# A change to a kernel

A Trainium2 kernel in raw Bass. Each change is traced through the code before it is run; then its result is given, and at the end why.

## The inputs

From the reference program:

~~~python
D_MODEL = 1024
BATCH = 1
SEQ = 256
DEPTH = 1
DEC_BATCH = 1
DEC_SEQ = 1024
PAST_LEN = 256
GRID_W = 64
NA_HEADS = 8
NA_HEAD_DIM = D_MODEL // 16
NA_WIDTH = NA_HEADS * NA_HEAD_DIM
NA_KH = 8
NA_KW = 16
POOL_WINDOWS = (2, 4, 8, 16)
POOL_GROUPS = 4
POOL_WIDTH = D_MODEL // 4
POOL_GROUP_DIM = POOL_WIDTH // POOL_GROUPS
CONV_WIDTH = D_MODEL // 4
CONV_K = 31
N_BRANCH = 3
N_IN = 3 * NA_WIDTH + POOL_WIDTH + 2 * CONV_WIDTH + N_BRANCH * D_MODEL
FFN_HIDDEN = ((8 * D_MODEL + 3 * 256 - 1) // (3 * 256)) * 256
N_MOD = 6
EPS = 1e-6
NEG_INF = -1e30
kernel_name = "hybrid_na_pool_conv_prefix_dit_step"
_drawn_inputs = setup_inputs
def setup_inputs(seed: int = 0) -> dict:
    key = jax.random.key(seed)
    ks = jax.random.split(key, 32)
    def nrm(k, shape, scale):
        return scale * jax.random.normal(k, shape, jnp.float32)
    D = D_MODEL
    kv_shape = (DEC_BATCH, DEPTH, PAST_LEN, NA_HEADS, NA_HEAD_DIM)
    return {
        "x_prompt": nrm(ks[0], (BATCH, SEQ, D), 1.0),
        "x_sample": nrm(ks[1], (DEC_BATCH, DEC_SEQ, D), 1.0),
        "cache_k": nrm(ks[2], kv_shape, 1.0),
        "cache_v": nrm(ks[3], kv_shape, 1.0),
        "c": nrm(ks[4], (DEC_BATCH, D), 1.0),
        "c_ctx": nrm(ks[5], (D,), 1.0),
        "w_mod": nrm(ks[6], (DEPTH, D, N_MOD * D), 0.5 * D ** -0.5),
        "b_mod": nrm(ks[7], (DEPTH, N_MOD * D), 0.02),
        "norm1_g": 1.0 + nrm(ks[8], (DEPTH, D), 0.05),
        "norm2_g": 1.0 + nrm(ks[9], (DEPTH, D), 0.05),
        "w_in": nrm(ks[10], (DEPTH, D, N_IN), D ** -0.5),
        "b_gate": nrm(ks[11], (DEPTH, N_BRANCH * D), 0.02),
        "rpb": nrm(ks[12], (DEPTH, NA_HEADS, 2 * NA_KH - 1, 2 * NA_KW - 1), 0.1),
        "w_oa": nrm(ks[13], (DEPTH, NA_WIDTH, D), NA_WIDTH ** -0.5),
        "w_pool": nrm(ks[14], (DEPTH, POOL_GROUPS, POOL_GROUP_DIM, POOL_GROUP_DIM), POOL_GROUP_DIM ** -0.5),
        "pool_scale": 1.0 + nrm(ks[15], (DEPTH, POOL_WIDTH), 0.05),
        "w_ob": nrm(ks[16], (DEPTH, POOL_WIDTH, D), POOL_WIDTH ** -0.5),
        "w_dw": nrm(ks[17], (DEPTH, CONV_K, CONV_WIDTH), CONV_K ** -0.5),
        "b_dw": nrm(ks[18], (DEPTH, CONV_WIDTH), 0.02),
        "conv_norm_g": 1.0 + nrm(ks[19], (DEPTH, CONV_WIDTH), 0.05),
        "conv_norm_b": nrm(ks[20], (DEPTH, CONV_WIDTH), 0.02),
        "w_oc": nrm(ks[21], (DEPTH, CONV_WIDTH, D), CONV_WIDTH ** -0.5),
        "w_out": nrm(ks[22], (DEPTH, D, D), D ** -0.5),
        "w_gu": nrm(ks[23], (DEPTH, D, 2 * FFN_HIDDEN), D ** -0.5),
        "w_down": nrm(ks[24], (DEPTH, FFN_HIDDEN, D), FFN_HIDDEN ** -0.5),
        "final_g": 1.0 + nrm(ks[25], (D,), 0.05),
    }
def setup_inputs(seed=0):
    import zlib
    import numpy as np
    out = dict(_drawn_inputs(seed))
    spreads = {}
    factors = {'cache_k': 6.071,
     'cache_v': 5.044,
     'norm2_g': 3.706,
     'b_gate': 8.0,
     'rpb': 64.0,
     'pool_scale': 7.856,
     'b_dw': 8.0,
     'conv_norm_g': 8.0,
     'conv_norm_b': 33.991}
    for name, (base, spread) in spreads.items():
        noise = np.random.default_rng([zlib.crc32(name.encode()), seed]).standard_normal(out[name].shape)
        drawn = base * np.exp(spread * noise) if base else spread * noise
        out[name] = __import__('jax').numpy.asarray(drawn.astype(out[name].dtype))
    for name, factor in factors.items():
        out[name] = (out[name] * factor).astype(out[name].dtype)
    return out
~~~

## The kernel

This version passes the check below. Parts that the changes do not touch are left out, as marked.

~~~python
import collections
from contextlib import ExitStack
import numpy as np
import concourse.bass as bass
from concourse import mybir
F32 = mybir.dt.float32
FR = mybir.dt.float32r
ACT = mybir.ActivationFunctionType
ALU = mybir.AluOpType
AX = mybir.AxisListType.X
P = 128
D = 1024
KD = D // P
# ... lines 14 to 19 left out
KH, KW, GW = 8, 16, 64
# ... lines 21 to 23 left out
HALF = CONV_K // 2
# ... lines 25 to 43 left out
TROWS, TCOLS = 8, 16
# ... lines 45 to 55 left out
def mod_bias(g, a, b, source, done):
    bm = g.cols[:, OFF["b_mod"] + a * KD:OFF["b_mod"] + b * KD]
    g.nc.vector.tensor_tensor(g.mod[:, a * KD:b * KD, :], source.rearrange("p (m j) -> p m j", j=2),
                              bm.rearrange("p (m j) -> p m j", j=1).broadcast_to([P, (b - a) * KD, 2]), ALU.add).then_inc(done, 1)
def mod_gain(g, n, gain, part, done):
    gv = g.cols[:, OFF[gain]:OFF[gain] + KD].rearrange("p (m j) -> p m j", j=1).broadcast_to([P, KD, 2])
    g.nc.vector.scalar_tensor_tensor(g.gain[:, n, :, :], g.mod[:, part * KD:(part + 1) * KD, :], 1.0, gv,
                                     ALU.add, ALU.mult).then_inc(done, 1)
class Pipe:
    def __init__(self, g, ctx):
        nc = g.nc
        sb = lambda name, shape, dt=F32: ctx.enter_context(nc.sbuf_tensor(name, shape, dt))
# ... lines 68 to 80 left out
RING = 4
X_GROUPS = ((0, 1), (1, 2), (2, 4), (4, 6), (6, 8), (8, 10))
MOD_AT = {(2, 2): (0,), (3, 0): (1,), (3, 1): (2,), (4, 0): (3,), (4, 1): (4,), (5, 0): (5,), (13, 2): (6,),
# ... lines 84 to 103 left out
def products(nc, out, wh, wl, ah, al, k, cols, first, last):
    for part, (w, a) in enumerate(((wh, ah), (wh, al), (wl, ah))):
        mm = nc.tensor.matmul(out, w, a[:, k, cols[0]:cols[1]], start=(first and part == 0), stop=(last and part == 2))
# ... lines 107 to 113 left out
def front_engines(g, W, held):
    nc = g.nc
    with ExitStack() as ctx:
# ... lines 117 to 120 left out
        sb = lambda name, shape, dt=F32: ctx.enter_context(nc.sbuf_tensor(name, shape, dt))
# ... lines 122 to 128 left out
        at = 0
# ... lines 130 to 155 left out
        mod_acc = sb("mod_acc", [P, 2, 2, 2 * P])
# ... lines 157 to 171 left out
        ck_turned, ck_out = sem("ck_turned"), sem("ck_out")
        pool_step, pooled = sem("pool_step"), sem("pooled")
        conv_step, conv_summed, sq_summed = sem("conv_step"), sem("conv_tiles_summed"), sem("ln_sq_summed")
        sq_ready, ln_step, silu_ready = sem("ln_sq"), sem("ln_step"), sem("ln_silu")
        turned, tok_ready = sem("kv_turned"), sem("kv_token_major")
        stored = (sem("evac_stored0"), sem("evac_stored1"))
        tok_stored, ck_stored, branch_stored = g.tok_stored, sem("ck_stored"), sem("mixer_branches_stored")
        mod_in = (sem("late_wmod_in0"), sem("late_wmod_in1"))
        acc_step, mod_used, mod_out, mod_step = sem("mod_acc_step"), sem("mod_acc_used"), sem("late_mod_out"), sem("late_mod_step")
        wv = g.d["w_in"].rearrange("(k p) n -> p k n", p=P)
        v_windows = g.v_windows.rearrange("(w t e c) n -> w e c t n", w=len(COL0), t=LAT // P, e=2)
        wmv = g.d["w_mod"].rearrange("(k p) n -> p k n", p=P)
# ... lines 184 to 190 stand in the diff
        RB_TILES = ((0, 4), (4, 8), (8, 10))
        rows = g.ps_all[:, 4:8, :].rearrange("p b n -> p (b n)")
        mod_cols = g.ps_all[:, 4, 0:8 * KD]
        SPLIT = (3, 5)
        PAIRS = [(c, f) for c in range(3) for f in range(KD)]
        flip = g.ps_all[:, 4:6, :]
        def token_pieces(a, b):
            return [(a, b, 0 if b <= LAT else 1)]
        def after(n):
            return (d_free if by_vector(JOBS[n]) else a_free), freed(n)
        def copied(u):
            n = JOB["unit", u, 2]
# ... lines 203 to 211 left out
        def sync(sp):
# ... lines 213 to 256 left out
            sp.dma_start(g.ident[:, :], g.d["ident"]).then_inc(const_in, 16)
# ... lines 258 to 326 left out
        def tensor(pe):
            def bank(n):
                if n >= RING:
                    pe.wait_ge(*after(n - RING))
                return g.ps_all[:, n % RING, :]
            def unit_chunk(u, c):
# ... lines 333 to 338 left out
                for k in range(KD):
                    w = slice(k * P, (k + 1) * P)
                    if u == 0 and c == 0:
                        pe.wait_ge(ah_ready, k + 1)
                        nc.tensor.matmul(out[:, 0:b - a], hi[:, w], g.AH[:, k, a:b], start=(k == 0), stop=False)
                        nc.tensor.matmul(out[:, 0:b - a], lo[:, w], g.AH[:, k, a:b], start=False, stop=False)
                        pe.wait_ge(al_ready, k + 1)
                        mm = nc.tensor.matmul(out[:, 0:b - a], hi[:, w], g.AL[:, k, a:b], start=False, stop=(k == KD - 1))
                        continue
                    if u == 0:
                        pe.wait_ge(al_ready, c * KD + k + 1)
                    mm = products(nc, out[:, 0:b - a], hi[:, w], lo[:, w], g.AH, g.AL, k, (a, b), k == 0, k == KD - 1)
# ... lines 351 to 361 stand in the diff
                    n = JOB[kind, 0, c]
                    out = bank(n)
                    for _, c0, w, tok in [p for p in PIECES if p[0] == c]:
                        at = padded(tok, 0, ctx_at)
                        mm = nc.tensor.matmul(out[:, c0:c0 + w], g.ones[:, :], x[:, at:at + w], start=True, stop=True)
                    mm.then_inc(done, 1)
            def pool_products():
                pe.wait_ge(wp_in, 64)
                for t in range(2):
                    pe.wait_ge(pooled, t + 1)
                    for c in range(3):
                        out = bank(JOB["pool", t, c])
# ... lines 374 to 377 left out
            def turn(u, parts):
# ... lines 379 to 381 left out
                if u >= U_K:
# ... lines 383 to 386 left out
                    for t in range(2):
                        mm = nc.tensor.transpose(flip[:, at % 2, t * P:(t + 1) * P], evac[:, u % 2, LAT + t * P:LAT + (t + 1) * P], g.ident[:, :])
                    mm.then_inc(turned, 1)
                    return
                for part in parts:
# ... lines 392 to 394 left out
                    for t in range(a, b):
                        mm = nc.tensor.transpose(flip[:, (at + part) % 2, (t - a) * P:(t - a + 1) * P], evac[:, u % 2, t * P:(t + 1) * P], g.ident[:, :])
                    mm.then_inc(turned, 1)
            def turn_cached_k():
                pe.wait_ge(ck_in, 16)
                for hp in range(4):
                    for t in range(2):
                        mm = nc.tensor.transpose(flip[:, hp // 2, (hp % 2) * 256 + t * P:(hp % 2) * 256 + (t + 1) * P],
                                                 cached_k[:, t, hp * P:(hp + 1) * P], g.ident[:, :])
                mm.then_inc(ck_turned, 1)
            def turn_rows(n):
                pe.wait_ge(x_in[n], 16)
                for t in range(*X_GROUPS[n]):
                    for h in range(2):
# ... lines 409 to 411 left out
                        for f in range(4):
                            mm = nc.tensor.transpose(banks[:, m % 2, f * P:(f + 1) * P], x_rows[:, t, (4 * h + f) * P:(4 * h + f + 1) * P], g.ident[:, :])
                        mm.then_inc(x_turned, 1)
            def turn_ctx(t):
                pe.wait_ge(x_in[len(X_GROUPS) - 1], 16)
                for h in range(2):
# ... lines 418 to 424 left out
                    for f in range(4):
                        mm = nc.tensor.transpose(g.ps_all[:, ctx_banks[m], f * P:(f + 1) * P], x_ctx[:, t, (4 * h + f) * P:(4 * h + f + 1) * P], g.ident[:, :])
# ... lines 427 to 446 left out
            def spread_rstd(c):
# ... lines 448 to 451 left out
                for t in range(a, b):
                    pe.wait_ge(diag_ready, t + 1)
                    mm = nc.tensor.matmul(RB[c][:, (t - a) * P:(t - a + 1) * P], g.ones[:, :], diag[:, t, :], start=True, stop=True)
# ... lines 455 to 458 left out
            def turn_modulation():
                for m in range(2 * KD):
                    if m % 4 == 0:
                        pe.wait_ge(*(rows_out_act, m // 8 + 1) if m // 4 % 2 == 0 else (rows_out_dve, m // 8 + 1))
                    mm = nc.tensor.transpose(mod_cols[:, 4 * m:4 * m + 4], mod_rows[0:4, m * P:(m + 1) * P], g.ident[0:4, 0:4])
# ... lines 464 to 497 left out
            for u in range(2, MIX):
                if u == 2:
                    turn_cached_k()
                for c in range(3):
# ... lines 502 to 509 left out
                    for n in MOD_AT.get((u, c), ()):
# ... lines 511 to 516 left out
        def scalar(act):
            def split(u):
# ... lines 519 to 523 left out
                nc.scalar.activation(w_slot(u)[0], W.raw[:, :], ACT.Copy).then_inc(W.hi_ready, 1)
            def evacuate(u, c):
                n = JOB["unit", u, c]
                a, b = CHUNKS[c]
                ps = g.ps_all[:, n % RING, :]
# ... lines 529 to 533 left out
                elif u in (4, 5):
                    for _, c0, w, tok in [p for p in PIECES if p[0] == c]:
                        at = padded(tok, 8, PCTX)
                        last = nc.scalar.activation(ppad[:, u - 4, at:at + w], ps[:, c0:c0 + w], ACT.Copy)
                    last.then_inc(a_free, 1)
                else:
# ... lines 540 to 544 left out
                    nc.scalar.activation(evac[:, u % 2, a:b], ps[:, 0:b - a], ACT.Copy).then_inc(a_free, 1)
            def token_major(u, parts):
                at = turns(u)
                if u >= U_K:
                    if 0 not in parts:
                        return
                    act.wait_ge(turned, at + 1)
                    act.wait_ge(tok_stored, stored_tokens(u))
                    nc.scalar.activation(kt_ctx[:, :, :], flip[:, at % 2, 0:256].rearrange("p (t n) -> p t n", t=2), ACT.Copy).then_inc(tok_ready, 1)
                    return
                for part in parts:
                    a, b = V_PARTS[part]
                    act.wait_ge(turned, at + part + 1)
# ... lines 558 to 563 stand in the diff
                    nc.scalar.activation(cached_kT[:, 2 * h:2 * h + 2, :], flip[:, h, :].rearrange("p (a t) -> p a t", a=2), ACT.Copy).then_inc(ck_out, 1)
            def upper(n):
                c, f = PAIRS[n]
                a, b = CHUNKS[c]
                if n % 2 == 0:
                    act.wait_ge(t_ready, n // 2 + 1)
                else:
                    act.wait_ge(mod1, 3)
                    act.wait_ge(xn_ready, n + 1)
                    if n >= 3:
                        act.wait_ge(al_ready, n - 2)
                    for p, q, j in token_pieces(a, b):
                        last = nc.scalar.activation(normed[:, n % 3, p - a:q - a], xn[:, f, p:q], ACT.Identity,
                                                    bias=g.mod[:, f, j:j + 1], scale=g.gain[:, 0, f, j:j + 1])
                    last.then_inc(act_scaled, 1)
                    act.wait_ge(act_scaled, n // 2 + 1)
                nc.scalar.activation(g.AH[:, f, a:b], normed[:, n % 3, 0:b - a], ACT.Copy).then_inc(ah_ready, 1)
# ... lines 581 to 584 left out
            nc.scalar.activation(c_stack[:, :, 0:2], g.cs[:, :].rearrange("p (k j) -> p k j", j=2), ACT.Copy).then_inc(stack_hi, 1)
            act.wait_ge(ones_ready, 1)
            nc.scalar.activation(tok[:, 1, 0:1], g.eps[:, 0:1], ACT.Sqrt).then_inc(table_ready, 1)
            def square_tile(t):
# ... lines 589 to 591 left out
                nc.scalar.activation(normed[:, :, :].rearrange("p b n -> p (b n)")[:, 0:D], src, ACT.Square,
                                     accum_out=tok[:, 0, t:t + 1]).then_inc(sq_done, 1)
            def lower_columns(t):
                act.wait_ge(x_turned, 2 * t + 2)
                nc.scalar.activation(XT[:, 4:8, t * P:(t + 1) * P], banks[:, 1, :].rearrange("p (f n) -> p f n", n=P), ACT.Copy).then_inc(xt_act, 1)
# ... lines 597 to 610 left out
            def wmod_upper(k):
# ... lines 612 to 615 left out
                for half in range(2):
                    nc.scalar.activation(wm_hi[:, s, half * D:(half + 1) * D], w_early[:, k % 4, half * D:(half + 1) * D], ACT.Copy).then_inc(wm_split, 1)
            def ctx_columns(t):
                for h in range(2):
                    m = 2 * t + h
                    act.wait_ge(ctx_turned, m + 1)
                    nc.scalar.activation(XT[:, 4 * h:4 * h + 4, LAT + t * P:LAT + (t + 1) * P], g.ps_all[:, ctx_banks[m], :].rearrange("p (f n) -> p f n", n=P),
                                         ACT.Copy).then_inc(xt_ctx_ready, 1)
# ... lines 624 to 637 left out
            for q in (0, 2):
                act.wait_ge(row_ready, q + 1)
                nc.scalar.activation(mod_rows[0:4, q * 512:(q + 1) * 512], rows[0:4, q * 512:(q + 1) * 512], ACT.Copy).then_inc(rows_out_act, 1)
# ... lines 641 to 647 left out
            split(2)
            evacuate(0, 1)
            evacuate(0, 2)
            for u in range(MIX):
                if u == 2:
                    cached_k_out()
                if u == 4:
                    act.wait_ge(zeroed, 3)
                if u == U_V:
                    act.wait_ge(spilled, 16)
                for c in range(3):
                    if u not in (0, 1, 3):
# ... lines 660 to 665 stand in the diff
                    act.wait_ge(d_free, freed(JOB["mean", 0, 2]))
                    for t, x in enumerate((sig, square)):
                        for a, b, at in ((0, LAT, 0), (LAT, T, CCTX)):
                            last = nc.scalar.activation(x[:, a:b], conv[:, t, at:at + b - a], ACT.Square)
                        last.then_inc(sq_ready, 1)
                if u == U_VAR:
                    for c in range(3):
                        n = JOB["var", 0, c]
                        a, b = CHUNKS[c]
                        act.wait_ge(done, n + 1)
                        nc.scalar.activation(sig[:, a:b], g.ps_all[:, n % RING, 0:b - a], ACT.Sqrt, bias=g.eps[:, 0:1], scale=1.0 / CW).then_inc(a_free, 1)
                if u == U_POOL:
                    for t in range(2):
                        for c in range(3):
                            n = JOB["pool", t, c]
                            a, b = CHUNKS[c]
                            act.wait_ge(done, n + 1)
                            nc.scalar.activation(ppad[:, t, a:b], g.ps_all[:, n % RING, 0:b - a], ACT.Copy,
                                                 scale=g.cols[:, OFF["pool_scale"] + t:OFF["pool_scale"] + t + 1]).then_inc(a_free, 1)
                    split(u + 2)
                if u == 15:
                    for t in range(2):
                        act.wait_ge(ln_step, 1 + 2 * (t + 1))
                        for n, at in ((LAT, 0), (CTX, CCTX)):
                            x = conv[:, t, at:at + n]
# ... lines 691 to 697 stand in the diff
                hi, lo = w_slot(u)
                nc.vector.tensor_tensor(lo, W.raw[:, :], hi.bitcast(F32), ALU.subtract).then_inc(W.lo_ready, 1)
            def modulation(n):
                b = n % 2
                dve.wait_ge(mod_in[b], 16 * (n // 2 + 1))
                if n >= 2:
                    dve.wait_ge(mod_used, n - 1)
                for k in range(KD):
                    for j in range(2):
                        w, c, acc = w_mod_sb[:, b, k * 2 * P:(k + 1) * 2 * P], g.cs[:, 2 * k + j:2 * k + j + 1], mod_acc[:, b, j, :]
                        if k == 0:
                            nc.vector.tensor_scalar(acc, w, c, None, ALU.mult).then_inc(acc_step, 1)
# ... lines 710 to 712 left out
            def glu_out(t, c):
# ... lines 714 to 716 left out
                for _, c0, w, tok in [p for p in PIECES if p[0] == c]:
                    at = padded(tok, HALF, HALF + LAT + HALF)
                    last = nc.vector.tensor_tensor(glu[:, t, at:at + w], g.ps_all[:, n % RING, c0:c0 + w], sig[:, tok:tok + w], ALU.mult)
                last.then_inc(d_free, 1)
            def taps(first, last):
                wd, bd = OFF["w_dw"], OFF["b_dw"]
                for k in range(first, min(last, CONV_K)):
# ... lines 724 to 749 left out
            def centre():
                for c in range(3):
                    n = JOB["mean", 0, c]
                    dve.wait_ge(done, n + 1)
                    for t in range(2):
                        for _, c0, w, tok in [p for p in PIECES if p[0] == c]:
                            at = padded(tok, 0, CCTX)
                            last = nc.vector.scalar_tensor_tensor(conv[:, t, at:at + w], g.ps_all[:, n % RING, c0:c0 + w], -1.0 / CW, conv[:, t, at:at + w], ALU.mult, ALU.add)
                    last.then_inc(d_free, 1)
            def normalise():
                dve.wait_ge(a_free, freed(JOB["var", 0, 2]))
                nc.vector.reciprocal(sig[:, :], sig[:, :]).then_inc(ln_step, 1)
                dve.wait_ge(ln_step, 1)
                for t in range(2):
# ... lines 764 to 770 stand in the diff
                dve.wait_ge(mod_step, 1)
                mod_gain(g, 1, "norm2_g", 4, mod_step)
            def scaled(n):
                c, f = PAIRS[n]
                a, b = CHUNKS[c]
                dve.wait_ge(xn_ready, n + 1)
                if n >= 3:
                    dve.wait_ge(al_ready, n - 2)
                for p, q, j in token_pieces(a, b):
                    last = nc.vector.tensor_scalar(normed[:, n % 3, p - a:q - a], xn[:, f, p:q], g.gain[:, 0, f, j:j + 1],
                                                   g.mod[:, f, j:j + 1], ALU.mult, ALU.add)
                last.then_inc(t_ready, 1)
# ... lines 783 to 787 left out
            nc.vector.memset(g.ones[:, :], 1.0)
            nc.vector.memset(g.eps[:, :], EPS).then_inc(ones_ready, 1)
            def columns(first, last):
                for t in range(first, last):
                    dve.wait_ge(x_turned, 2 * t + 1)
                    nc.vector.tensor_copy(XT[:, 0:4, t * P:(t + 1) * P], banks[:, 0, :].rearrange("p (f n) -> p f n", n=P)).then_inc(xt_ready, 1)
            def diagonals(c):
# ... lines 795 to 798 left out
                for t in range(a, b):
                    nc.vector.tensor_scalar(diag[:, t, :], g.ident[:, :], tok[:, 0, t:t + 1], None, ALU.mult).then_inc(diag_ready, 1)
# ... lines 801 to 806 left out
            def normed_rows(c, first, last):
# ... lines 808 to 814 left out
                for f in range(first, last):
# ... lines 816 to 835 left out
            nc.vector.tensor_tensor(g.mod[:, 0:2 * KD, :], both[:, :, 0, :], g.cols[:, OFF["b_mod"]:OFF["b_mod"] + 2 * KD].rearrange("p (m j) -> p m j", j=1).broadcast_to([P, 2 * KD, 2]),
                                    ALU.add).then_inc(mod1, 1)
            dve.wait_ge(mod1, 1)
            nc.vector.tensor_tensor(g.mod[:, 0:2 * KD, :], g.mod[:, 0:2 * KD, :], both[:, :, 1, :], ALU.add).then_inc(mod1, 1)
# ... lines 840 to 892 left out
        def gpsimd(pool):
# ... lines 894 to 896 left out
            for a in (0, HALF + LAT, CB - HALF):
                last = nc.gpsimd.memset(glu[:, :, a:a + HALF], 0.0)
            last.then_inc(zeroed, 1)
# ... lines 900 to 912 left out
def window_start(row):
    return min(max(row - KH // 2, 0), ROWS - KH)
# ... lines 915 to 943 left out
def attention_engines(g, G, sem, front):
# ... lines 945 to 947 left out
    with ExitStack() as ctx:
        sb = lambda name, shape, dt=F32: ctx.enter_context(nc.sbuf_tensor(name, shape, dt))
# ... lines 950 to 963 left out
        psG = g.ps_all[:, 0:2, :]
        psS_local, psS_past = g.ps_all[:, 3, 0:LOCAL], g.ps_all[:, 4, 0:PAST]
        psT = g.ps_all[:, 5:7, :].rearrange("p b n -> p (b n)")
        psV = (g.ps_all[:, 2, :], g.ps_all[:, 7, :])
# ... lines 968 to 994 left out
        def sync(sp):
# ... lines 996 to 1008 left out
            def load_b(h, half):
# ... lines 1010 to 1013 left out
                for r in range(TROWS):
                    row = TROWS * half + r
                    first = window_start(row)
                    at = first - half * KH // 2
                    sp.dma_start(bias_src[r * TCOLS:(r + 1) * TCOLS, half, at:at + KH, :], rpb_rows(g, h, first - row + KH - 1)).then_inc(b_in[half], 16)
# ... lines 1019 to 1073 left out
        def tensor(pe):
# ... lines 1075 to 1110 left out
            def turn(s):
                pe.wait_ge(normal, s + 1)
                for bank, bl in enumerate(blocks(s % QT)):
                    if bl:
                        pe.wait_ge(p_lo[bank], b0(s) if bank == 0 else s)
                        for j, _ in bl:
                            mm = nc.tensor.transpose(psT[:, turned_at(j):turned_at(j) + P], prob[:, s % 3, j * P:(j + 1) * P], g.ident[:, :])
# ... lines 1118 to 1145 left out
        def scalar(act):
            def split(u):
# ... lines 1148 to 1150 left out
                nc.scalar.activation(W.hi[:, u % 2, :], W.raw[:, :], ACT.Copy).then_inc(W.hi_ready, 1)
            def prepare(what, h):
                b = h % 2
                if what == "k":
                    act.wait_ge(k_in, h * 32 + 32)
                    nc.scalar.activation(KA[:, b, :], kq_src[:, :], ACT.Copy).then_inc(k_hi, 1)
                elif what == "q":
                    act.wait_ge(q_in, h * 32 + 32)
                    for out, src in by_tiles(QS[:, b, :], kq_src):
                        nc.scalar.activation(out, src, ACT.Copy, scale=DH ** -0.5).then_inc(q_hi, 1)
                elif what == "v":
                    act.wait_ge(v_in, h * 48 + 48)
                    nc.scalar.activation(VV[:, b, :, 0:DH], v_src, ACT.Copy).then_inc(v_hi, 1)
# ... lines 1164 to 1171 left out
            def exponential(s):
# ... lines 1173 to 1176 left out
                nc.scalar.activation(pr[:, LOCAL:PCOLS], psS_past, ACT.Exp, bias=c[:, 2:3], accum_out=c[:, 4:5]).then_inc(past_ready, 1)
                if plan:
                    nc.scalar.activation(pr[:, 0:LOCAL], pr[:, 0:LOCAL], ACT.Exp, bias=c[:, 2:3], accum_out=c[:, 3:4]).then_inc(local_ready, 1)
            def upper(s):
                if s >= 2:
                    act.wait_ge(times_v, s - 1)
                for bank, bl in enumerate(blocks(s % QT)):
                    if bl:
                        act.wait_ge(t_done[bank], (b0(s) if bank == 0 else s) + 1)
                        j0, j1 = bl[0][0], bl[-1][0] + 1
                        nc.scalar.activation(PT[:, s % 2, j0:j1, 0:P], psT[:, turned_at(j0):turned_at(j0) + (j1 - j0) * P].rearrange("p (j n) -> p j n", n=P), ACT.Copy).then_inc(p_hi[bank], 1)
            def lower_rows(h, half):
# ... lines 1189 to 1192 left out
                nc.scalar.activation(OLO[:, 0:b - a], OT[64:P, a:b], ACT.Copy).then_inc(olo_ready, 1)
# ... lines 1194 to 1378 left out
HTILES = HID // P
# ... lines 1380 to 1406 left out
MOD_BANK = 7
# ... lines 1408 to 1430 left out
HALF_K = HTILES // 2
# ... lines 1432 to 1445 left out
READ = {"P2": 0, "P6": 4, "P5": 8, "P3": 12}
# ... lines 1447 to 1478 left out
def rear_engines(g, G, sem, attention):
    nc = g.nc
    W, g_stored = G.W, G.stored
    with ExitStack() as ctx:
        R0 = g.operands_end + 4 * (KD * P) * 5
        at = lambda name, shape, offset, dt=F32: nc.alloc_sbuf_tensor_at(name, shape, dt, offset=R0 + offset)
# ... lines 1485 to 1494 left out
        diag = at("diag1", [P, 6 * P], N0 + 5120)
        sq = at("square", [P, 3, WIDE], N0 + 11264)
        tok = at("tok_rstd", [P, 3, NT], N0 + 17408)
        T2 = at("T2", [P, 4, WIDE], 32768)
        TH = at("T_hi", [P, 3, 4 * WIDE], ROW, FR)
        TL = at("T_lo", [P, 3, 4 * WIDE], ROW + 24576, FR)
        gated = at("silu_a", [P, 3, WIDE], N0 + 8192)
        prod = at("hidden", [P, 3, WIDE], N0)
        w_pair = [at(f"w_pair{b}", [P, KD, 2 * P], 8192 * b) for b in range(2)]
        SH = at("slot_hi", [P, SLOT_RING - 4, WIDE], 16384, FR)
        SL = at("slot_lo", [P, SLOT_RING - 4, WIDE], 28672, FR)
# ... lines 1506 to 1511 stand in the diff
        total7 = hidden_in[:, 4:8, WIDE:LAT]
        KEPT = [2048 * n for n in range(4)] + [30720 + 2048 * n for n in range(5)] + [N0 - 8192 + 2048 * n for n in range(12)] + [23552]
        kept = [at(f"kept{n}", [P, WIDE], offset) for n, offset in enumerate(KEPT)]
        kept_a, kept_b = kept[:HALF_K], kept[HALF_K:]
        g_row_last = at("final_g_row_last", [P, D], 0)
        sq_last = at("square_last", [P, WIDE], 4096)
        tok_last = at("tok_last", [P, 4, 2], 6144)
        gain_diag = at("final_gain_diag", [P, KD, P], 19456)
        Y = [at("Y0", [P, KD, WIDE], ROW), at("Y1", [P, KD, WIDE], ROW + 16384), at("Y2", [P, KD, CTX], ROW + 32768)]
        gain_cols = at("final_g_cols", [P, KD], 29696)
        sumsq2 = at("sumsq2", [P, T], 8192)
# ... lines 1523 to 1551 left out
        gate2_in, acc_step, gate2_done, gate2_out, mod_step = sem("gate2_in"), sem("gate2_acc_step"), sem("gate2_done"), sem("gate2_out"), sem("gate2_step")
# ... lines 1553 to 1574 left out
        def bank_of(job):
            return g.ps_all[:, REAR_AT[job] % R_RING, :]
# ... lines 1577 to 1619 left out
        def down_bank(name, m):
            if name == "ctx":
                return g.ps_all[:, 4 + m // 2, (m % 2) * CTX:(m % 2 + 1) * CTX]
            return g.ps_all[:, 4 * (ROUND[name] % 2) + m, :]
        def final_bank(job):
            return g.ps_all[:, FINAL_AT[job] % FINAL_RING, :]
# ... lines 1626 to 1686 left out
        def sync(sp):
# ... lines 1688 to 1769 left out
            def spill(c, first, last):
                a, b = RCH[c]
                sp.wait_ge(*released(("wo", last - 1, c)))
                sp.dma_start(g.d["xT"][first:last, :, a:b].rearrange("k p t -> p k t"), X[c][:, first:last, :]).then_inc(spilled[c], 16)
# ... lines 1774 to 1816 left out
            def load_final(quarter, first, last):
# ... lines 1818 to 1820 left out
                sp.dma_start(Y[c][:, first:last, :], g.d["xT"][first:last, :, a:b].rearrange("k p t -> p k t")).then_inc(y_in[quarter], 16)
# ... lines 1822 to 1934 left out
        def tensor(pe):
# ... lines 1936 to 1969 left out
            def token_sums(job, total, rest, tiles):
                out = bank(job)
                for n, t in enumerate(tiles):
                    nc.tensor.matmul(out[:, n:n + 1], total[:, t * P:(t + 1) * P], g.ones[:, 0:1], start=True, stop=False)
                    mm = nc.tensor.matmul(out[:, n:n + 1], rest(t), g.ones[:, 0:1], start=False, stop=True)
# ... lines 1975 to 1983 left out
            def spread(c):
# ... lines 1985 to 1987 left out
                for n in range((b - a) // P):
                    pe.wait_ge(diag_ready, (0 if c in FIRST_PASS else 6) + n0 + n + 1)
                    mm = nc.tensor.matmul(out[:, n * P:(n + 1) * P], g.ones[:, :], diag[:, (n0 + n) * P:(n0 + n + 1) * P], start=True, stop=True)
# ... lines 1991 to 2005 left out
            def quarter_product(p, name):
                out = g.ps_all[:, product_bank(p, name), :]
# ... lines 2008 to 2019 left out
                            w = slice(k * P, (k + 1) * P)
                            mm = products(nc, out[:, n * CTX:(n + 1) * CTX], hi[:, w], lo[:, w], g.AH, g.AL, 4 * half + k, (LAT, T),
                                          half == 0 and k == 0, half == 1 and k == 3)
                else:
                    hi, lo = slot(8 * p + SLOTS_OF[name][0])
                    ah, al, k0, a = operands[name]
                    for k in range(4):
                        w = slice(k * P, (k + 1) * P)
                        mm = products(nc, out, hi[:, w], lo[:, w], ah, al, k0 + k, (a, a + WIDE), k == 0, k == 3)
                mm.then_inc(prod_done, 1)
            def gate2_products(n):
# ... lines 2031 to 2044 stand in the diff
                    pe.wait_ge(*emptied(DOWN_PRODUCTS[ROUND[name] - 2], m))
                elif m % 2 == 0:
                    pe.wait_ge(*emptied("P5", m // 2))
            def down_group(n):
                name, k = DOWN[n]
                hi, lo = down_weights(n)
                th, tl = token_split(n)
                pe.wait_ge(*weights_split(n))
                pe.wait_ge(hd_lo, n + 1)
                for m in range(KD if name == "ctx" else 4):
                    if k == 0:
                        down_bank_wait(name, m)
                    if name == "ctx":
                        if k == 0 and m % 2 == 0:
                            pe.wait_ge(zeros_ready, 1)
                            nc.tensor.matmul(g.ps_all[:, 4 + m // 2, :], zeros[:, 0:P], zeros[:, :], start=True, stop=False)
                        w = (m // 4, slice(m % 4 * P, (m % 4 + 1) * P))
                        first, last = False, k == HTILES - 1
                        mm = down_products(down_bank(name, m), hi[:, w[0], w[1]], lo[:, w[0], w[1]], th, tl, first, last and m % 2 == 1)
                    else:
                        w = slice(m * P, (m + 1) * P)
                        first, last = k == 0, k == HALF_K - 1
                        mm = down_products(down_bank(name, m), hi[:, w], lo[:, w], th, tl, first, last)
                    if last:
                        mm.then_inc(m_done, 1)
                if not last:
                    mm.then_inc(k_done, 1)
            def down_products(out, wh, wl, th, tl, first, last):
                nc.tensor.matmul(out, wh, th, start=first, stop=False)
                nc.tensor.matmul(out, wh, tl, start=False, stop=False)
                return nc.tensor.matmul(out, wl, th, start=False, stop=last)
# ... lines 2076 to 2081 left out
            def final_stat(c):
# ... lines 2083 to 2086 left out
                for n, t in enumerate(range(RCH[c][0] // P, RCH[c][1] // P)):
                    mm = nc.tensor.matmul(out[:, n:n + 1], sumsq2[:, t * P:(t + 1) * P], g.ones[:, 0:1], start=True, stop=True)
                mm.then_inc(f_done, 1)
            def turn(t, half):
# ... lines 2091 to 2101 left out
                for f in range(4):
                    m = 4 * half + f
                    mm = nc.tensor.transpose(out[:, f * P:(f + 1) * P], Y[c][:, m, x:x + P], g.ident[:, :])
# ... lines 2105 to 2156 left out
        def scalar(act):
            def split(u):
# ... lines 2159 to 2161 left out
                nc.scalar.activation(weights(u)[0], W.raw[:, :], ACT.Copy).then_inc(W.hi_ready, 1)
            def split_branch(n):
                act.wait_ge(b_in[n % 3], 16 * (n // 3 + 1))
                nc.scalar.activation(BH[:, STAGED[n], :], rows[:, n % 3, 0:T], ACT.Copy).then_inc(b_hi, 1)
# ... lines 2166 to 2178 left out
            def upper(q):
                a, b = RCH[q % 3]
                act.wait_ge(mixed, q + 1)
                nc.scalar.activation(g.AH[:, q // 3, a:b], rows[:, q % 3, 0:b - a], ACT.Copy).then_inc(m_hi, 1)
# ... lines 2183 to 2201 left out
            def normed_upper(n):
                c, f = NORM[n]
                a, b = RCH[c]
                if c in SECOND_PASS:
# ... lines 2206 to 2209 left out
                    nc.scalar.activation(X[c][:, f, :], X[c][:, f, :], ACT.Identity, scale=g.gain[:, 1, f, 0:1], bias=g.mod[:, 3 * KD + f, 0:1]).then_inc(t_ready, 1)
                act.wait_ge(t_ready, n + 1)
                nc.scalar.activation(g.AH[:, f, a:b], X[c][:, f, :], ACT.Copy).then_inc(ah_ready, 1)
# ... lines 2213 to 2220 left out
            def t_upper(k):
                act.wait_ge(t_step, T_OPS * (k + 1))
                t = slice(k * WIDE, (k + 1) * WIDE)
                for n, x in enumerate((X[0][:, k, :], X[1][:, k, :], X[0][:, 4 + k, :])):
                    nc.scalar.activation(TH[:, n, t], x, ACT.Copy).then_inc(t_hi, 1)
            def t2_upper(k):
                nc.scalar.activation(g.AH[:, k, WIDE:LAT], T2[:, k, :], ACT.Copy).then_inc(t2_hi, 1)
            def split_down(n):
# ... lines 2229 to 2241 left out
                nc.scalar.activation(down_weights(n)[0], weight_operand(n), ACT.Copy).then_inc(W.hi_ready, 1)
            def upper_slot(n):
# ... lines 2244 to 2252 left out
                elif n >= 2:
                    act.wait_ge(t2_lo, 4)
                else:
                    act.wait_ge(t_lo, 12)
                nc.scalar.activation(tiles4(slot(n)[0]), in_pair(p, idx), ACT.Copy).then_inc(s_hi, 1)
            def copy_product(p):
                i, side = divmod(p, 2)
                act.wait_ge(prod_done, PRODUCT_AT[p, "P1"] + 1)
                if i:
                    act.wait_ge(*buffer_free(i - 1, "21" if side else "11", side))
                else:
                    act.wait_ge(*released(("b", 1, 2)))
# ... lines 2265 to 2270 stand in the diff
                if name == "ctx":
                    act.wait_ge(prod_done, PRODUCT_AT[p, "X1"] + 1)
                    if (i - 1, name) in QUARTER_AT:
                        act.wait_ge(h_stored[name], stored_count(i - 1, name))
                    nc.scalar.activation(x, g.ps_all[:, product_bank(p, "X0"), :], ACT.Silu).then_inc(q_ready, 1)
                    return
                act.wait_ge(summed, sum_count(p, name))
                nc.scalar.activation(x, x, ACT.Silu).then_inc(q_ready, 1)
            def hidden_upper(n):
                name, k = DOWN[n]
                if name in SUM_B:
# ... lines 2282 to 2286 left out
                nc.scalar.activation(token_split(n)[0], token_operand(n), ACT.Copy).then_inc(hd_hi, 1)
            def copy_tile(name, m):
# ... lines 2289 to 2292 left out
                nc.scalar.activation(total[:, m, :], down_bank(name, m), ACT.Copy).then_inc(copied_out, 1)
# ... lines 2294 to 2299 left out
            def final_scale(n):
# ... lines 2301 to 2304 left out
                nc.scalar.activation(Y[c][:, m, :], Y[c][:, m, :], ACT.Copy, scale=gain_cols[:, m:m + 1]).then_inc(y_scaled_act, 1)
            def last_squares(t, half):
# ... lines 2307 to 2315 left out
                nc.scalar.activation(sq_last[:, :], final_bank(job), ACT.Square, accum_out=tok_last[:, half, t - LAT // P:t - LAT // P + 1]).then_inc(last_squared, 1)
# ... lines 2317 to 2319 left out
            def last_scale(t):
                act.wait_ge(last_step, 2)
                act.wait_ge(y_gained, 4)
                for half in range(2):
                    part = y_out[t % 5][:, half * 512:(half + 1) * 512]
                    nc.scalar.activation(part, part, ACT.Copy, scale=tok_last[:, 3, t - LAT // P:t - LAT // P + 1]).then_inc(y_last_act, 1)
            def y_half(t, half):
# ... lines 2327 to 2331 left out
                nc.scalar.activation(y_out[t % 5][:, half * 512:(half + 1) * 512], final_bank(job), ACT.Copy, scale=tok[:, 1, t:t + 1]).then_inc(y_free, 1)
# ... lines 2333 to 2389 left out
            for p in range(PAIRS_FFN):
# ... lines 2391 to 2399 left out
                    upper_slot(n + 2)
                    upper_slot(n + 3)
                if side == 0:
                    gate_quarter(i, "ctx")
                if more:
                    copy_product(p + 1)
                    upper_slot(n + 4)
                if side == 0:
                    gate_quarter(i, "21")
                    gate_quarter(i, "22")
                if more:
                    for idx in range(5, 8):
# ... lines 2412 to 2420 stand in the diff
                name, k = DOWN[n]
                if n == 6:
                    act.wait_ge(zeroed, 2)
                    nc.scalar.activation(zeros[:, :], sumsq2[:, 0:WIDE], ACT.Copy).then_inc(zeros_ready, 1)
                if name in ("P2", "P6", "P5") and 3 <= k < 7:
                    copy_tile({"P2": "P1", "P6": "P7", "P5": "P4"}[name], k - 3)
                if name == "P6" and k >= 7:
                    final_square(k - 7)
                elif name == "P4" and k < 4:
                    final_scale(k)
                elif name == "ctx" and (k < 4 or k in (6, 7)):
                    for m in range(2):
# ... lines 2433 to 2496 left out
        def vector(dve):
# ... lines 2498 to 2513 left out
            def residual(m, c):
# ... lines 2515 to 2517 left out
                nc.vector.scalar_tensor_tensor(X[c][:, m, :], bank_of(job)[:, 0:chunk(c)], g.mod[:, 2 * KD + m, j:j + 1], X[c][:, m, :],
                                               ALU.mult, ALU.add).then_inc(d_free, 1)
            def diagonals(group, first, count):
# ... lines 2521 to 2523 left out
                for n in range(count):
                    nc.vector.tensor_scalar(diag[:, n * P:(n + 1) * P], g.ident[:, :], tok[:, 1, first + n:first + n + 1], None, ALU.mult).then_inc(diag_ready, 1)
            def normalise(c, between={}):
# ... lines 2527 to 2532 left out
                def begin(f):
# ... lines 2534 to 2542 left out
                    nc.vector.tensor_scalar(x, x, g.gain[:, 1, f, j:j + 1], g.mod[:, 3 * KD + f, j:j + 1], ALU.mult, ALU.add).then_inc(t_ready, 1)
# ... lines 2544 to 2589 left out
            def add(p, name):
# ... lines 2591 to 2606 left out
                nc.vector.tensor_tensor(temp[TEMP[out][side]][:, :], g.ps_all[:, product_bank(p, source), :], temp[TEMP[first][side]][:, :],
                                        ALU.add).then_inc(summed, 1)
            def hidden_quarter(i, name):
# ... lines 2610 to 2612 left out
                if name == "ctx":
                    dve.wait_ge(prod_done, PRODUCT_AT[p, "X1"] + 1)
                    src = g.ps_all[:, product_bank(p, "X0"), :]
                else:
                    dve.wait_ge(summed, sum_count(p, name))
                    src = x
                nc.vector.scalar_tensor_tensor(x, src, 1.0, y, ALU.mult, ALU.mult).then_inc(h_ready, 1)
            def gate2(n):
                dve.wait_ge(gate2_in, 16 * (n + 1))
                if n:
                    dve.wait_ge(gate2_done, n)
                for k in range(KD):
                    for j in range(2):
                        w, c, acc = w_gate2[:, k, :], g.cs[:, 2 * k + j:2 * k + j + 1], gate2_acc[:, j, :]
                        if k == 0:
                            nc.vector.tensor_scalar(acc, w, c, None, ALU.mult).then_inc(acc_step, 1)
                        else:
# ... lines 2630 to 2636 stand in the diff
                dve.wait_ge(mod_step, 1)
            def difference(out, first, second, sign):
                return nc.vector.scalar_tensor_tensor(out, first, 1.0, second, ALU.mult, ALU.add if sign > 0 else ALU.subtract)
            def kept_weights(k):
                n = DOWN_AT["P1", k]
                dve.wait_ge(side_in[k % 2], 16 * (k // 2 + 1))
                dve.wait_ge(*weight_loaded(n))
                difference(kept_a[k][:, :], down_raw(n), kept_a[k][:, :], -1).then_inc(sum_a, 1)
            def weight_sum(n):
                name, k = DOWN[n]
                if name not in SUM_A or name == "P1":
                    return
# ... lines 2649 to 2677 left out
            def gated_add(c, m, source, j=0):
                return nc.vector.scalar_tensor_tensor(Y[c][:, m, :], source, g.mod[:, 5 * KD + m, j:j + 1], Y[c][:, m, :], ALU.mult, ALU.add)
# ... lines 2680 to 2717 left out
            def diagonal(m):
                nc.vector.tensor_tensor(gain_diag[:, m, :], g.ident[:, :], g_row[:, m * P:(m + 1) * P], ALU.mult).then_inc(gain_ready, 1)
# ... lines 2720 to 2930 left out
def build(nc, arrays, phases=9, scratch_kind="Internal"):
# ... lines 2932 to 2938 left out
    with ExitStack() as ctx:
        sb = lambda name, shape, dt=F32: ctx.enter_context(nc.sbuf_tensor(name, shape, dt))
        g.cols = sb("cols", [P, NCOLS])
        g.mod = sb("mod", [P, 6 * KD, 2])
        g.gain = sb("gain", [P, 2, KD, 2])
        g.cs = sb("silu_c", [P, 2 * KD])
        g.ident = sb("ident", [P, P])
        g.ones = sb("ones", [P, P])
# ... lines 2947 to 2949 left out
        g.ps_all = ctx.enter_context(nc.psum_tensor("ps_all", [P, 8, 512], F32))
        g.ps = g.ps_all[:, 0:6, :].rearrange("p (s c) n -> p s c n", s=2)
        g.aux = g.ps_all[:, 6:8, :]
# ... lines 2953 to 2957 left out
def lay_out(i):
    both = np.stack([columns(i["c"][0]), columns(i["c_ctx"])], axis=2).reshape(P, 2 * KD)
# ... lines 2960 to 2967 left out
    row = np.arange(P)[:, None] // GW
    seen = (np.arange(WIN)[None] >= row) & (np.arange(WIN)[None] < row + KH)
    inv = []
    for w in (2, 4, 8, 16):
        row = []
        for n in (LAT, CTX):
            t = np.arange(n)
            row.append(1.0 / (np.clip(t - w // 2 + w, 0, n) - np.clip(t - w // 2, 0, n)))
        inv.append(np.concatenate(row))
    a = {
        "cols": np.ascontiguousarray(np.concatenate(packed, axis=1)),
        "ident": np.eye(P, dtype=np.float32),
# ... lines 2980 to 2999 left out
~~~

## The check

Each version is built for the chip and then run in the instruction-level simulator with its race detector on. The run must end, and the outputs must be finite and agree with the reference within bounds. A version can fail by a data race, a semaphore race, a deadlock, NaN or inf, wrong values, a read of memory that it has not written, or a refusal by the build. The simulator fills memory that was never written with NaN and refuses most reads of bytes that still belong to an earlier tile. The race detector takes semaphore waits and drains, with what follows from them, as order. Queue order serves between TensorE's matmuls and transposes, except in the row-tile case below; on another engine it does not order a compute instruction's write after an earlier compute instruction's read, whatever the distance. It also counts as data races, when nothing orders them, two engines on one PSUM bank and 32-partition quadrant, reads included; two matmuls from different row tiles of one tiling mode into one bank and quadrant; and two Pool instructions in which different Q7 cores both read or both write the same 16 partitions, the cores being counted from each operand's start partition. A wait on an engine's compute instruction covers its earlier compute instructions. Most reads of SBUF or PSUM bytes last written under another tensor's name are refused, padding included.

## Change 1, to the kernel above

~~~diff
--- before.py
+++ after.py
@@ -184,7 +184,7 @@
         NG = 3 * D // (2 * P)
         MOD0 = 2 * D
         STEPS = 2 * KD
-        modp = g.aux[:, 1, 0:2 * 3 * KD]
+        mod_turns = g.aux
         banks = g.ps_all[:, 0:2, :]
         ctx_banks = (0, 1, 6, 7)
         RB = (g.ps_all[:, 2, :], g.ps_all[:, 3, :], g.ps_all[:, 5, 0:CTX])
@@ -351,11 +351,12 @@
                 mm.then_inc(done, 1)
             def modulation(n):
                 pe.wait_ge(acc_step, STEPS * (n + 1))
+                if n >= 2:
+                    pe.wait_ge(mod_out, n - 1)
                 for m in range(2):
                     for j in range(2):
-                        c = 4 * n + 2 * m + j
-                        mm = nc.tensor.matmul(modp[:, c:c + 1], mod_acc[:, n % 2, j, m * P:(m + 1) * P],
-                                              g.ones[:, 0:1], start=True, stop=True)
+                        at = (2 * m + j) * P
+                        mm = nc.tensor.transpose(mod_turns[:, n % 2, at:at + P], mod_acc[:, n % 2, j, m * P:(m + 1) * P], g.ident[:, :])
                 mm.then_inc(mod_used, 1)
             def channel_sums(kind, x, ctx_at):
                 for c in range(3):
@@ -558,6 +559,14 @@
                     if part == 0 and u > U_V:
                         act.wait_ge(tok_stored, stored_tokens(u))
                     nc.scalar.activation(vt[:, a:b, :], flip[:, (at + part) % 2, 0:(b - a) * P].rearrange("p (t n) -> p t n", n=P), ACT.Copy).then_inc(tok_ready, 1)
+            def mod_sums(n):
+                act.wait_ge(mod_used, n + 1)
+                for m in range(2):
+                    for j in range(2):
+                        at, row = (2 * m + j) * P, 2 * KD + 2 * n + m
+                        last = nc.scalar.activation(mod_turns[:, n % 2, at:at + P], mod_turns[:, n % 2, at:at + P], ACT.Copy,
+                                                    accum_out=g.mod[:, row, j:j + 1])
+                last.then_inc(mod_out, 1)
             def cached_k_out():
                 act.wait_ge(ck_turned, 1)
                 for h in range(2):
@@ -660,6 +669,8 @@
                         evacuate(u, c)
                     if c != 1 and U_V < u <= U_Q:
                         token_major(u - 1, (0, 1) if c == 0 else (2,))
+                    for n in MOD_AT.get((u, c), ()):
+                        mod_sums(n)
                 if u and u + 2 <= MIX and u != U_POOL:
                     split(u + 2)
                 if u == U_MEAN:
@@ -691,7 +702,6 @@
                             nc.scalar.activation(x, x, ACT.Silu, bias=g.cols[:, OFF["cn_b"] + t:OFF["cn_b"] + t + 1],
                                                  scale=g.cols[:, OFF["cn_g"] + t:OFF["cn_g"] + t + 1]).then_inc(silu_ready, 1)
             act.wait_ge(mod_used, NG)
-            nc.scalar.activation(g.mod[:, 2 * KD:5 * KD, :], modp.rearrange("p (m j) -> p m j", j=2), ACT.Copy).then_inc(mod_out, 1)
         def vector(dve):
             def lower(u):
                 dve.wait_ge(W.hi_ready, u + 1)
@@ -764,7 +774,7 @@
                     for a, n, at in ((0, LAT, 0), (LAT, CTX, CCTX)):
                         nc.vector.tensor_tensor(conv[:, t, at:at + n], conv[:, t, at:at + n], sig[:, a:a + n], ALU.mult).then_inc(ln_step, 1)
             def late_mod():
-                dve.wait_ge(mod_out, 1)
+                dve.wait_ge(mod_out, len(MOD_AT))
                 mod = g.mod[:, 2 * KD:5 * KD, :]
                 nc.vector.tensor_tensor(mod, mod, g.cols[:, OFF["b_mod"] + 2 * KD:OFF["b_mod"] + 5 * KD].rearrange("p (m j) -> p m j", j=1).broadcast_to([P, 3 * KD, 2]),
                                         ALU.add).then_inc(mod_step, 1)
@@ -1506,6 +1516,7 @@
         temp = [at(f"quarter{n}", [P, WIDE], N0 + 2048 * n) for n in range(8)]
         gate2_acc = at("gate2_acc", [P, 2, P], N0 + 16384)
         w_gate2 = W.raw[:, :].rearrange("p (k n) -> p k n", n=P)
+        gate2_turned = lambda n, j: g.ps_all[:, MOD_BANK, (2 * (n % 2) + j) * P:(2 * (n % 2) + j + 1) * P]
         hidden_in = at("hidden_in", [P, KD, T], -20480 - ROW)
         raw_rows = at("w_down_rows", [P, KD, T], -20480 - 2 * ROW)
         total1 = raw_rows[:, 4:8, WIDE:LAT]
@@ -2031,14 +2042,16 @@
                 if n == 0:
                     pe.wait_ge(*released(last_ring_job(MOD_BANK)))
                 pe.wait_ge(acc_step, STEPS * (n + 1))
+                if n >= 2:
+                    pe.wait_ge(gate2_out, n - 1)
                 for j in range(2):
-                    mm = nc.tensor.matmul(g.ps_all[:, MOD_BANK, 2 * n + j:2 * n + j + 1], gate2_acc[:, j, :], g.ones[:, 0:1], start=True, stop=True)
+                    mm = nc.tensor.transpose(gate2_turned(n, j), gate2_acc[:, j, :], g.ident[:, :])
                 mm.then_inc(gate2_done, 1)
             def down_bank_wait(name, m):
                 if name in ("P1", "P2"):
                     n = 4 * ROUND[name] + m
                     if n == MOD_BANK:
-                        pe.wait_ge(gate2_out, 1)
+                        pe.wait_ge(gate2_out, KD)
                     else:
                         pe.wait_ge(*product_read(*[product for i, product in enumerate(RINGED) if i % PRODUCT_RING == n][-1]))
                 elif name != "ctx":
@@ -2265,6 +2278,11 @@
                     for b in range(3):
                         act.wait_ge(first_stored[b], 32)
                 nc.scalar.activation(temp[TEMP["11"][side]][:, :], g.ps_all[:, product_bank(p, "P1"), :], ACT.Copy).then_inc(copied, 1)
+            def gate2_sums(n):
+                act.wait_ge(gate2_done, n + 1)
+                for j in range(2):
+                    last = nc.scalar.activation(gate2_turned(n, j), gate2_turned(n, j), ACT.Copy, accum_out=g.mod[:, 5 * KD + n, j:j + 1])
+                last.then_inc(gate2_out, 1)
             def gate_quarter(i, name):
                 p = 2 * i
                 x = temp[TEMP[name][0]][:, :]
@@ -2412,9 +2430,8 @@
                         upper_slot(n + idx)
                 if side == 0:
                     gate_quarter(i, "12")
-                if p == KD:
-                    act.wait_ge(gate2_done, KD)
-                    nc.scalar.activation(g.mod[:, 5 * KD:6 * KD, :], g.ps_all[:, MOD_BANK, 0:2 * KD].rearrange("p (m j) -> p m j", j=2), ACT.Copy).then_inc(gate2_out, 1)
+                if 1 <= p <= KD:
+                    gate2_sums(p - 1)
             for n in range(len(DOWN)):
                 split_down(n)
                 hidden_upper(n)
@@ -2630,7 +2647,7 @@
                             dve.wait_ge(acc_step, STEPS * n + 2 * k + j - 1)
                             nc.vector.scalar_tensor_tensor(acc, w, c, acc, ALU.mult, ALU.add).then_inc(acc_step, 1)
             def gate2_bias():
-                dve.wait_ge(gate2_out, 1)
+                dve.wait_ge(gate2_out, KD)
                 gate2_mod = g.mod[:, 5 * KD:6 * KD, :]
                 nc.vector.tensor_tensor(gate2_mod, gate2_mod, g.cols[:, OFF["b_mod"] + 5 * KD:OFF["b_mod"] + 6 * KD].rearrange("p (m j) -> p m j", j=1).broadcast_to([P, KD, 2]),
                                         ALU.add).then_inc(mod_step, 1)
~~~

### Trace

1. Hunks in order.
- 184: `modp` (columns of bank 7) is replaced by `mod_turns = g.aux`, PSUM banks 6 and 7.
- 351: PE `modulation(n)` gains `wait_ge(mod_out, n - 1)`; four matmuls become four transposes into bank 6 + n % 2, columns `(2m+j)*128`.
- 558: new ACT `mod_sums(n)`: waits `mod_used`, copies in place in PSUM, `accum_out` into `g.mod[:, 16+2n+m, j]`, increments `mod_out`.
- 660: `mod_sums` is called for each n in `MOD_AT.get((u, c), ())`.
- 691: the single ACT copy of `modp` with its `mod_out` increment is removed; `wait_ge(mod_used, NG)` stays.
- 764: `late_mod` waits `mod_out >= len(MOD_AT)` instead of 1.
- 1506: `gate2_turned(n, j)`: bank 7, columns `(2*(n%2)+j)*128`.
- 2031: PE `gate2_products` gains `wait_ge(gate2_out, n - 1)` and transposes; `down_bank_wait` waits `gate2_out >= KD`.
- 2265: new ACT `gate2_sums(n)`: waits `gate2_done >= n+1`, works in place in bank 7, accumulates into `g.mod[:, 40+n, j]`.
- 2412: `gate2_sums(p - 1)` for p = 1..8 replaces the single copy at `p == KD`.
- 2630: `gate2_bias` waits `gate2_out >= KD`.

2. Values and shapes. The old matmul gave `out[m] = sum_p acc[p, m]`. The transpose puts `acc[p, m]` at partition m, column p, and `accum_out` sums along the free dimension: the same number. NG = 3072/256 = 12. Rows `16 + 2n + m` run from 16 (n = 0, m = 0) to 39 (n = 11, m = 1), the range `2*KD:5*KD`; old column `4n+2m+j` mapped to the same row and j. Rear rows 40..47 equal `5*KD:6*KD`. Each transpose is [128, 128] fp32 from SBUF into PSUM, and the last ends at column 512, inside the bank. The ACT write to PSUM is 4-byte. No operand breaks a rule of the Trainium skill, "PSUM — Partial Sum Buffer".

3. Front ring: can PE write a bank while ACT is in it? n = 0 uses bank 6, n = 1 bank 7, with no wait on `mod_out`. n = 2 uses bank 6 after `mod_out >= 1`, which is the last ACT instruction of `mod_sums(0)`. n = 6 uses bank 6 after `mod_out >= 5`, covering `mod_sums(4)`. n = 11 uses bank 7 after `mod_out >= 10`, covering `mod_sums(9)`. While ACT runs `mod_sums(n-1)` it is in the other bank. `act.wait_ge(mod_used, n + 1)` orders each read after its transposes. The alternation is by whole banks, so the ring is closed.

4. Bank 6 is new to this use. `ctx_banks = (0, 1, 6, 7)`: ACT `ctx_columns` reads banks 6 (m = 2) and 7 (m = 3), incrementing `xt_ctx_ready` in order. Whatever ordered the old bank 7 write after the m = 3 read is a wait on a later ACT instruction, which covers m = 2. `flip` is banks 4 and 5 and the job ring banks 0..3. The handover of banks 6 and 7 to the attention phase (`psT`, `psV`) lies in lines left out.

5. `len(MOD_AT)` against NG = 12. The printed entries hold one n each: seven keys for n = 0..6. The rest of the dictionary is left out, so the key count cannot be formed. If it is 12, the wait covers every `mod_sums`. If fewer, `late_mod` would touch rows ACT has not finished. The printed lines do not decide it.

6. Front cycles. PE `modulation(n)` waits for `mod_sums(n-2)`, which ACT issues at the same (u, c) key as PE's `modulation(n-2)`, after `evacuate(u, c)` where that is called. For n = 2 at (3, 1), `mod_sums(0)` sits at (2, 2) and needs `mod_used >= 1`. DVE `modulation(n)` still waits `mod_used >= n - 1` for `mod_acc`. No cycle shows; the placing of DVE's calls is left out.

7. Rear ring: is it also split by bank? `gate2_turned = lambda n, j: g.ps_all[:, MOD_BANK, ...]` keeps every n in bank 7, all 128 partitions. n = 0 takes columns 0:128 and 128:256, n = 1 takes 256:384 and 384:512, n = 2 returns to 0:256. The two slots are halves of one bank.

8. First trips.
- PE `gate2_products(0)`: waits `acc_step >= 16`, writes columns 0:256, `gate2_done = 1`.
- ACT `gate2_sums(0)` at the end of p = 1: waits `gate2_done >= 1`, reads and writes columns 0:256, `gate2_out = 1`.
- DVE `gate2(1)`: waits `gate2_done >= 1`, rebuilds `gate2_acc`, `acc_step = 32`.
- PE `gate2_products(1)`: `if n >= 2` is false, so its only wait is `acc_step >= 32`; it writes columns 256:512 of bank 7.
Both `gate2_sums(0)` and `gate2_products(1)` follow `gate2_done = 1`. ACT's wait does not put it after `gate2_products(1)`, which sets `gate2_done = 2`, and PE's wait does not put it after `gate2_sums(0)`.

9. Middle and last trips. n = 4 waits `gate2_out >= 3`, covering `gate2_sums(2)`, the same columns, but not `gate2_sums(3)` in columns 256:512. n = 7 waits `gate2_out >= 6`, leaving `gate2_sums(6)` free. The same gap stands on all seven neighbouring pairs. The Trainium skill, "PSUM — Partial Sum Buffer", states that two engines on one bank and quadrant collide even at disjoint columns, and that the guard must be by bank and quadrant, not by address. The check counts this as a data race.

10. Does an indirect order close the gap? Either ACT must wait, directly or through another engine, on the last transpose of `gate2_products(n+1)` or a later PE instruction before `gate2_sums(n)`, or PE must wait, likewise, on an ACT instruction at or after `gate2_sums(n)`. In trip p, ACT's printed waits on PE, besides the `gate2_done` wait of `gate2_sums` itself, are `copy_product(p + 1)` with `prod_done >= PRODUCT_AT[p+1, "P1"] + 1` and the ctx `gate_quarter`. With `gate2_sums(p - 1)` last in trip p, these cover `gate2_products(p)` only if PE issues it before product P1 of pair p + 1. The lines placing `gate2_products` in PE's loop are left out. The old code read once, behind `act.wait_ge(gate2_done, KD)` after all writes, so it needed no such order; that wait went with the removed block. No printed line supplies it.

11. Remaining counts. `gate2_out` rises once for each p = 1..8 and ends at 8 = KD. `down_bank_wait` and `gate2_bias` wait for 8, which covers all ACT accesses to bank 7 and rows 40..47. PE's `gate2_out >= n - 1` needs ACT's trip p = n - 1 finished, well behind PE's n. Both increments come from one engine each, so each wait has one meaning. No SBUF is added.

12. Weighing. The front ring is closed by `pe.wait_ge(mod_out, n - 1)` with one bank per slot. The `len(MOD_AT)` count is open, and would, if short, also show as a race on `g.mod`. The rear ring puts PE transposes for n + 1 and ACT's in-place copies for n in bank 7 with no printed wait between them; only lines left out could order them, and they would have to do so on seven pairs. The forecast is a PSUM bank conflict in bank 7, first between `gate2_sums(0)` and `gate2_products(1)`.

Verdict before the run: it fails with a data race (chance of passing: 27 in 100).

### Result

The version failed with a data race.

~~~text
PsumBankConflict: PSUM bank conflict (core 0): Activation READ(ps_all) and the earlier PE WRITE(ps_all) both use PSUM bank 7, partitions 0-31, and nothing orders them: the earlier instruction is PE instruction #6035 and engine Activation is only synchronized with PE instructions through #6021.
Prior Instruction I-8911 :  PE Matmult out=[dt.float32@ps_all_set+3968:[[4096, 128], [1, 128]]] in=[dt.float32@ident_set:[[128, 128], [1, 128]], dt.float32@gate2_acc_88_set+128:[[256, 128], [1, 128]]] start_tensor_calc=True stop_tensor_calc=True is_transpose=True tile_size=(128, 128) tile_position=(0, 0)  update:S[gate2_done]++1
Current Instruction I-15351 : ACT Activation wait:S[gate2_done]>=1 out=[dt.float32@ps_all_set+3584:[[4096, 128], [1, 128]], dt.float32@mod_set+80:[[96, 128], [1, 1]]] in=[dt.float32@ps_all_set+3584:[[4096, 128], [1, 128]], 0, 1, 0] func=ActivationFunctionType.Copy 
~~~

## Trying a fix

Step 8 found it. ACT I-15351, waiting `gate2_done>=1` at offset 3584 (bank 7, column 0), is `gate2_sums(0)`; PE I-8911, #6035, at 3968 (column 384), is `gate2_products(1)`, j = 1. ACT knows PE only through #6021. PE must wait for `gate2_sums(n - 1)`.

~~~diff
--- before.py
+++ after.py
@@ -2043,6 +2043,6 @@
                     pe.wait_ge(*released(last_ring_job(MOD_BANK)))
                 pe.wait_ge(acc_step, STEPS * (n + 1))
-                if n >= 2:
-                    pe.wait_ge(gate2_out, n - 1)
+                if n:
+                    pe.wait_ge(gate2_out, n)
                 for j in range(2):
                     mm = nc.tensor.transpose(gate2_turned(n, j), gate2_acc[:, j, :], g.ident[:, :])
~~~

Each `gate2_products(n)` after the first now follows `gate2_sums(n - 1)`, so bank 7 never has both engines in it. The new risk is a deadlock if ACT's trip n needs PE or DVE work queued behind these transposes. For n = 1 the message helps: ACT needed PE only through #6021, before #6035. Later trips, with `gate_quarter` in the even ones, rest on left-out placements that are likely the same, so a pass is likely. Chance of passing: 82 in 100.

The patched version passed the check.

The run confirms the order and shows no deadlock; it was not made on a chip. The patch cures the fault and gives up the overlap of `gate2_products(n)` with `gate2_sums(n - 1)`; the second slot now buys nothing. "PE must wait" is too strong: step 10's other order would serve. The forecast guessed at left-out placements.

## Why change 1 failed

The guard of `gate2_products` protects a slot's columns, but the rule covers the whole bank: by the Trainium skill, "PSUM — Partial Sum Buffer", two engines in one bank and quadrant collide even at disjoint columns. Before the change, one read behind `act.wait_ge(gate2_done, KD)` followed all the writes. By that page a chip run goes wrong when the two overlap in time: `PSUM_COLLISION`, wrong reads, dropped writes.

The trace in hindsight. Steps 7, 8 and 9 decided it, and they hold. Step 12 named the reported pair.

Step 10 rested on the left-out placing of `gate2_products`; the message settles it for the first pair, and reports none of the other six. Step 4 guessed at what orders the bank 6 writes after `ctx_columns`. Steps 5 and 6 rested on the unprinted rest of `MOD_AT` and on DVE's call placing. Step 11's "well behind PE's n" had no printed support either, since the place of `gate2_products` in PE's loop is left out. The patched version keeps `mod_turns = g.aux` and `len(MOD_AT)` unchanged, so the check found no fault in those places; that says nothing about the chip.

To carry over. When a PSUM staging area is double-buffered between TensorE writes and ScalarE or VectorE accesses, check that the slots lie in different banks or quadrants. If they are column halves of one bank, have the writer of slot n wait for the reader of n − 1, not n − 2, unless another wait already keeps the two apart.
